# A change to a kernel

A Trainium2 kernel in raw Bass. Each change is traced through the code before it is run; then its result is given, and at the end why.

## The inputs

From the reference program:

~~~python
D_MODEL = 1024
BATCH = 1
SEQ = 512
DEPTH = 1
MEM_LEN = 256
HG_HEADS = 4
HG_KEY_DIM = 128
HG_VAL_DIM = 128
HG_KW = HG_HEADS * HG_KEY_DIM
HG_VW = HG_HEADS * HG_VAL_DIM
HG_CHUNK = 64
ATT_Q_HEADS = 8
ATT_KV_HEADS = 2
ATT_GROUP = ATT_Q_HEADS // ATT_KV_HEADS
ATT_HEAD_DIM = 64
ATT_QW = ATT_Q_HEADS * ATT_HEAD_DIM
ATT_KVW = ATT_KV_HEADS * ATT_HEAD_DIM
WINDOW = 128
ATT_BLOCK = 128
ROPE_THETA = 500000.0
ROT_DIM = ATT_HEAD_DIM // 4
MEM_HEADS = 4
MEM_HEAD_DIM = D_MODEL // MEM_HEADS
D_FF = 2816
CONV_WIDTH = 3
NORM_EPS = 1e-6
IN_SPLITS = (HG_KW, HG_KW, HG_KW, HG_VW, HG_VW, ATT_QW, ATT_KVW, ATT_KVW, D_MODEL, D_MODEL)
IN_COLS = sum(IN_SPLITS)
SPLIT_IDX = [int(c) for c in np.cumsum(IN_SPLITS)[:-1]]
DEPTH_2 = 2
N_EVEN = (DEPTH_2 + 1) // 2
N_ODD = DEPTH_2 // 2
POOL_WINDOWS = (2, 4, 8, 16)
POOL_GROUPS = len(POOL_WINDOWS)
POOL_DIM = D_MODEL // 2
POOL_GROUP_DIM = POOL_DIM // POOL_GROUPS
MLA_HEADS = 8
QK_NOPE_DIM = D_MODEL // 16
Q_BLOCK = 128
def setup_inputs(seed=0):
    out = dict(first_inputs(seed))
    for name, value in second_inputs(seed + 1).items():
        if name != "x":
            out[name + "_2"] = value
    return out
def setup_inputs(seed=0):
    import zlib
    import numpy as np
    out = dict(_drawn_inputs(seed))
    spreads = {}
    factors = {'norm_mix': 3.517,
     'hg_norm': 5.359,
     'attn_sink': 64.0,
     'norm_mem': 8.0,
     'norm_mem_kv': 8.0,
     'norm_ffn': 2.682,
     'conv_b': 7.71,
     'a_q_a_norm_2': 8.0,
     'a_kv_a_norm_2': 5.766,
     'a_q_head_norm_2': 8.0,
     'a_k_head_norm_2': 8.0,
     'ffn2_norm_2': 7.688,
     'a_pool_scale_2': 7.448}
    for name, (base, spread) in spreads.items():
        noise = np.random.default_rng([zlib.crc32(name.encode()), seed]).standard_normal(out[name].shape)
        drawn = base * np.exp(spread * noise) if base else spread * noise
        out[name] = __import__('jax').numpy.asarray(drawn.astype(out[name].dtype))
    for name, factor in factors.items():
        out[name] = (out[name] * factor).astype(out[name].dtype)
    return out
~~~

## The kernel

This version passes the check below. Parts that the changes do not touch are left out, as marked.

~~~python
from contextlib import ExitStack
import numpy as np
import concourse.bass as bass
from concourse import mybir
F32 = mybir.dt.float32
F32R = mybir.dt.float32r
U8 = mybir.dt.uint8
I32 = mybir.dt.int32
ALU = mybir.AluOpType
ACT = mybir.ActivationFunctionType
AX = mybir.AxisListType
P = 128
S = 512
D = 1024
KT = D // P
MEM = 256
FF = 2816
FT = FF // P
HEADS = 4
HK = 128
BLK = S // P
WIN_HEADS, WIN_KV, WIN_D = 8, 2, 64
WIN_TILES = WIN_HEADS // 2
MEM_HEADS, MEM_D = 4, 256
MLA_HEADS, MLA_NOPE, MLA_ROPE, MLA_V = 8, 64, 32, 64
MLA_QK = MLA_NOPE + MLA_ROPE
Q_LORA, KV_LORA, POOL = 384, 256, 512
# ... lines 28 to 31 left out
PHASES = [
# ... lines 33 to 36 left out
    ("a_in", 5, 10), ("mla", 3, 20), ("a_out", 4, 8),
# ... lines 38 to 42 left out
C0, T0 = {}, {}
_c = _t = 0
for _name, _n, _m in PHASES:
    C0[_name], T0[_name] = _c, _t
    _c, _t = _c + _n, _t + _m
CHUNKS = _c
RESIDUALS = ["mix_out", "mem_o", "down0", "down1", "a_out", "down2", "down3", "c_out", "down4"]
R0 = {name: KT * i for i, name in enumerate(RESIDUALS)}
N0 = {name: i for i, name in enumerate(RESIDUALS)}
COL = {}
_at = 0
for _name, _n in [("norm_mix", 8), ("norm_mem", 8), ("norm_mem_kv", 8), ("norm_ffn", 8), ("final_norm", 8),
                  ("ffn1_0", 8), ("ffn1_1", 8), ("mix_0", 8), ("mix_1", 8), ("ffn2_0", 8), ("ffn2_1", 8),
                  ("hg_norm", 4), ("conv_b", 22), ("conv_w0", 22), ("conv_w1", 22), ("conv_w2", 22),
                  ("q_a_norm", 3), ("kv_a_norm", 2), ("q_head", 1), ("k_head", 1), ("k_rope", 1), ("eps_qk", 1), ("pool_scale", 4),
                  ("cc_w0", 8), ("cc_w1", 8), ("cc_w2", 8), ("sink", 8), ("lb0", 8), ("lb1", 8),
                  ("inv_freq", 1), ("rot_sign", 1), ("eps", 1), ("eps_sq", 1), ("both", 8), ("root", 8)]:
    COL[_name] = _at
    _at += _n
# ... lines 62 to 68 stand in the diff
NCONST = _at
def row(tensor, i):
    if isinstance(i, int):
        return tensor[:, i, :]
# ... lines 73 to 77 left out
def free(ap, offset, dims):
    return bass.AP(tensor=ap.tensor, offset=ap.offset + offset, ap=[ap.ap[0]] + dims)
def build(nc, stream, x_in, mem_in, pos_in, par_in, const_in, out):
    ctx = ExitStack()
    with ctx:
# ... lines 83 to 88 left out
        def place(name, offset, shape, dt=F32):
            return nc.alloc_sbuf_tensor_at(name, shape, dt, offset=offset)
# ... lines 91 to 94 left out
        def hid(tile):
            return HID + TILE * tile
# ... lines 97 to 107 left out
        par = place("par", take(4 * NPAR), [P, NPAR])
        const2 = place("const2", take(4 * 2 * P), [P, 2 * P])
        ident, ones = const2[:, 0:P], const2[:, P:2 * P]
# ... lines 111 to 133 left out
        KC = [sq, ssum]
        A = [place(f"A{e}", hid(40) if e == 0 else TMP, [P, BLK, S]) for e in range(2)]
# ... lines 136 to 143 left out
        band, perm1 = wa_const[:, 0:384], wa_const[:, 384:512]
# ... lines 145 to 176 left out
        lat = place("lat", hid(5), [P, 6, S])
# ... lines 178 to 181 left out
        pl_hi = place("pl_hi", hid(21), [P, 4, S], F32R)
        pl_lo = place("pl_lo", hid(25), [P, 4, S], F32R)
        win = place("win", hid(36), [P, 7, PAD + S])
# ... lines 185 to 199 stand in the diff
        l_pT = [place(f"l_pT{e}", hid(14 + 3 * e), [P, 3, S]) for e in range(2)]
        o_t = [place(f"o_t{e}", hid(6 + e), [P, BLK, P]) for e in range(2)]
        cc_hi = place("cc_hi", hid(0), [P, KT, S], F32R)
# ... lines 203 to 207 left out
        ps = nc.alloc_psum_tensor("ps", [P, 8, S], F32)
# ... lines 209 to 213 left out
        acc_evac = sem("acc_evac")
# ... lines 215 to 247 left out
        rope2_landed, lat_sq, lat_stat, lat_std, lat_recip, lat_n, lat_hi_ready, lat_ready = (
            sem("rope2_landed"), sem("lat_sq"), sem("lat_stat"), sem("lat_std"), sem("lat_recip"), sem("lat_n"), sem("lat_hi_ready"), sem("lat_ready"))
        u_pad, pool_step, pl_hi_ready, pl_ready, mla_tile, cat0_hi, cat0_ready = (
            sem("u_pad"), sem("pool_step"), sem("pl_hi_ready"), sem("pl_ready"), sem("mla_tile"), sem("cat0_hi"), sem("cat0_ready"))
        mla_const, t5_ready, kr_sum, kr_copied = sem("mla_const"), sem("t5_ready"), sem("kr_sum"), sem("kr_copied")
        hd_sq, hd_stat, hd_std, hd_rstd = sem("hd_sq"), sem("hd_stat"), sem("hd_std"), sem("hd_rstd")
        rq_turned = sem("rq_turned")
        hd_rhi_ready, hd_rsplit, la_spread, la_norm = sem("hd_rhi_ready"), sem("hd_rsplit"), sem("la_spread"), sem("la_norm")
# ... lines 256 to 261 left out
        def pc(name, i, n=1):
            k = COL[name] + i
            return par[:, k:k + n] if isinstance(k, int) else par[:, bass.ds(k, n)]
        def cc(name, n):
            return const_in[:, CCOL[name]:CCOL[name] + n]
        UPS = {f"up{i}": i for i in range(5)}
        FOLLOWED = {
            "mix_out": "norm_mem", "mem_o": "norm_ffn", "down0": "both", "down1": "mix_0",
            "a_out": "ffn2_0", "down2": "ffn1_1", "down3": "mix_1", "c_out": "ffn2_1", "down4": None}
        SCALE = {"mix_out": 1.0, "mem_o": 1.0, "down0": 1.0, "down1": 0.5, "a_out": 1.0, "down2": 0.5, "down3": 0.5,
                 "c_out": 1.0, "down4": 0.5}
        XR0, _n = {}, 0
        for name in RESIDUALS:
            XR0[name] = KT + _n
            _n += KT if FOLLOWED[name] else 0
        STATS = ["mix_out", "mem_o", "down0", "renorm", "down1", "a_out", "down2", "down3", "c_out"]
        NS0 = {name: 1 + i for i, name in enumerate(STATS)}
        MLA_LAST = [7, 12, 19]
        def mla_done(engine, i):
            if i in MLA_LAST:
                engine.wait_ge(chunk_done, C0["mla"] + MLA_LAST.index(i) + 1)
# ... lines 283 to 288 stand in the diff
        TURNED_OF = {b: range(max(b - 1, 0), min(b + 2, BLK)) for b in range(BLK)}
        WINDOW_BANKS = [[2, 3, 4], [0, 1, 5]]
        WINDOW_AT = {1: (0, 0), 2: (1, 0), 0: (2, 0), 3: (2, 2 * P)}
# ... lines 292 to 314 left out
        def _(sp):
            def load(c, slot):
                src = stream[c] if isinstance(c, int) else stream[bass.ds(c, 1)].rearrange("a p n -> p (a n)")
                sp.dma_start(stage[slot][:, :], src).then_inc(landed[slot], 16)
# ... lines 319 to 336 left out
        def _(act):
            def split_hi(c):
# ... lines 339 to 345 left out
                act.activation(w_hi[slot][:, :], stage[slot][:, :], ACT.Copy).then_inc(hi_ready, 1)
            def stat(n, bias_scale=1.0 / D):
                act.wait_ge(stat_done, n + 1)
                act.activation(ssum[:, :], ps[:, 4, :], ACT.Sqrt, bias=pc("eps", 0), scale=bias_scale).then_inc(std_ready, 1)
            def residual(name):
                r0, t0, c0 = XR0[name], T0[name], C0[name]
                gain = FOLLOWED[name]
                per = 6 if name.startswith("down") else 2
                def step(it):
                    for pair in range(2):
                        for k in range(per // 2):
                            split_hi((c0 + 2 + pair * (per // 2) + k, it * per))
                        for e in range(2):
                            m = 2 * pair + e
                            if gain:
                                act.wait_ge(acc_evac, it * 4 + t0 + m + 1)
                                act.activation(row(x_hi, it * 4 + m), row(h, it * 4 + m), ACT.Copy,
                                               scale=pc(gain, it * 4 + m)).then_inc(x_hi_ready, 1)
                            if name == "down0":
                                act.wait_ge(both_ss, past(it * 4 + m))
                                act.activation(sq_b[:, e, :], row(h, it * 4 + m), ACT.Square,
                                               scale=pc("root", it * 4 + m)).then_inc(both_sq, 1)
# ... lines 368 to 372 left out
            def up(name):
                c0, t0, f0, conv = C0[name], T0[name], FT * UPS[name], name == "up0"
                def step(it):
                    split_hi((c0 + 2, it * 2))
                    for e in range(2):
# ... lines 378 to 380 left out
                        else:
                            act.wait_ge(acc_evac, it * 4 + t0 + e + 1)
                            act.activation(gate_b[:, e, 1:1 + S], gate_b[:, e, 1:1 + S], ACT.Silu).then_inc(silu_ready, 1)
                    split_hi((c0 + 3, it * 2))
                    for e in range(2):
                        act.wait_ge(prod_ready, it * 2 + f0 + e + 1)
                        act.activation(row(f_hi, it * 2 + e), up_b[:, e, :], ACT.Copy).then_inc(f_hi_ready, 1)
                walk(act, FT // 2, step)
            act.dma_start(par[:, :], par_in).then_inc(par_landed, 16)
            act.dma_start(const2[:, :], const_in[:, 0:2 * P]).then_inc(par_landed, 16)
            def first_piece(c, i):
                at = slice(i * S, (i + 1) * S)
                act.activation(w_hi[c][:, at], stage[c][:, at], ACT.Copy).then_inc(hi_ready if i == 3 else first_hi, 1)
# ... lines 394 to 482 left out
            def exponentials(v):
                j, p = v // 2, v % 2
                act.wait_ge(wa_max, 2 * v + 2)
                for n in range(BLK):
                    b, c = WINDOW_AT[n]
                    w = len(WINDOW_OF[n]) * P
                    act.activation(w_s[p][:, b, c:c + w], ps[:, WINDOW_BANKS[p][b], c:c + w], ACT.Exp,
                                   bias=small[:, 4 * p + n:4 * p + n + 1], accum_out=small[:, 8 + 4 * p + n:9 + 4 * p + n])
                act.activation(small[:, 16 + 4 * p:20 + 4 * p], small[:, 4 * p:4 * p + 4], ACT.Exp,
                               bias=pc("sink", j + 4 * p)).then_inc(wa_exp, 1)
            def turned(v):
                p = v % 2
                act.wait_ge(wa_turned, v + 1)
                act.activation(w_pT[p][:, 2, :], ps[:, WINDOW_BANKS[p][2], :], ACT.Copy).then_inc(wa_pT_act, 1)
            def out_hi(j):
                act.wait_ge(wa_back, j + 1)
                act.activation(att_hi[:, j, :], ps[:, 7, :], ACT.Copy).then_inc(wa_hi, 1)
# ... lines 500 to 503 left out
            act.activation(va[:, :, :], ps[:, 7, :].rearrange("p (a n) -> p a n", a=BLK), ACT.Copy).then_inc(va_ready, 1)
# ... lines 505 to 513 left out
            def mem_rounded(a, b):
                for k in range(a, b):
                    act.wait_ge(mem_n, k + 1)
                    act.activation(mem_hi[:, k, :], mem_t[:, k % 2, :], ACT.Copy).then_inc(mem_hi_ready, 1)
            c0 = C0["merge"]
            for j in range(4):
                split_hi((c0 + 2 + j, 0))
                for e in range(2):
                    act.wait_ge(mrg_sum, 2 * j + e + 1)
                    act.activation(mrg_hi[:, 2 * j + e, :], gates(j)[1][:, e, :], ACT.Copy).then_inc(mrg_hi_ready, 1)
# ... lines 524 to 527 left out
            act.activation(mem_r, ps[:, 5, 0:MEM], ACT.Sqrt, bias=pc("eps", 0), scale=1.0 / D).then_inc(mem_std, 1)
            mem_rounded(0, KT)
            residual("mix_out")
            def mem_chunks(name, to):
                c0, t0, n0 = C0[name], T0[name], 0 if name == "mem_k" else 4
                def step(it):
                    for j in range(2):
# ... lines 535 to 537 left out
                        act.activation(to(it * 2 + j), ps[:, b:b + 2, 0:MEM], ACT.Copy).then_inc(mem_kv, 1)
# ... lines 539 to 543 left out
            def q_rounded(u):
# ... lines 545 to 547 left out
                act.activation(qm_hi[u % 2][:, :, :], qm[:, :, :], ACT.Copy).then_inc(qm_hi_ready, 1)
            def exponentials(u):
                e = u % 2
                act.wait_ge(ma_max, u * 2 + 2)
                for n in range(BLK):
                    ins = act.activation(m_p[e][:, n, :], ps[:, 4 + n // 2, (n % 2) * MEM:(n % 2 + 1) * MEM], ACT.Exp,
                                         bias=small[:, 4 * e + n:4 * e + n + 1], scale=MEM_D ** -0.5,
                                         accum_out=small[:, 8 + 4 * e + n:9 + 4 * e + n])
                ins.then_inc(ma_exp, 1)
            def divided(u):
# ... lines 558 to 560 left out
                for n in range(BLK):
                    ins = act.activation(m_p[e][:, n, :], m_p[e][:, n, :], ACT.Copy, scale=small[:, 24 + 4 * e + n:25 + 4 * e + n])
# ... lines 563 to 568 left out
            for u in range(MEM_HEADS):
                more = u + 1 < MEM_HEADS
                act.wait_ge(ma_turned, u + 1)
                act.activation(pm_hi[:, :, :], ps[:, 6:8, :], ACT.Copy).then_inc(pm_hi_ready, 1)
# ... lines 573 to 577 left out
                act.activation(mo_hi[:, 2 * u:2 * u + 2, :], ps[:, 6:8, :], ACT.Copy).then_inc(ma_hi, 1)
# ... lines 579 to 586 left out
            act.wait_ge(stat_done, NS0["down0"] + 1)
            act.activation(both_sum, ps[:, 5, :], ACT.Sqrt, bias=pc("eps_sq", 0), scale=1.0 / D).then_inc(std_ready, 1)
            up("up1")
            stat(NS0["renorm"])
# ... lines 591 to 597 stand in the diff
            split_hi((c0 + 2, 0))
            split_hi((c0 + 3, 0))
            act.wait_ge(rope2_landed, 48)
# ... lines 601 to 615 stand in the diff
                               scale=1.0 / (Q_LORA if i == 0 else KV_LORA)).then_inc(lat_std, 1)
            split_hi((c0 + 5, 0))
            for n, i in enumerate((3, 4, 0, 1, 2)):
                act.wait_ge(lat_n, n + 1)
                act.activation(lat_hi[:, i, :], lat[:, i, :], ACT.Copy).then_inc(lat_hi_ready, 1)
# ... lines 621 to 652 stand in the diff
                act.wait_ge(la_max, 2 * v + 2)
                for n in range(BLK):
                    b, c = CAUSAL_AT[n + 1]
                    w = (n + 1) * P
                    ins = act.activation(l_p[e][:, b, c:c + w], ps[:, 3 * e + b, c:c + w], ACT.Exp, bias=small[:, 4 * e + n:4 * e + n + 1],
                                         scale=rq[:, 8 * n + v:8 * n + v + 1], accum_out=small[:, 8 + 4 * e + n:9 + 4 * e + n])
                ins.then_inc(la_exp, 1)
            def turned(v):
                e = v % 2
                act.wait_ge(la_turned, v + 1)
                act.activation(l_pT[e][:, 1, :], ps[:, 3 * e + 1, :], ACT.Copy).then_inc(la_pT_act, 1)
            def out_hi(pair):
                act.wait_ge(la_back, pair + 1)
                act.activation(cat_hi[1][:, pair, :], ps[:, 7, :], ACT.Copy).then_inc(la_hi, 1)
            exponentials(0)
            for v in range(MLA_HEADS):
                turned(v)
                if v + 1 < MLA_HEADS:
# ... lines 671 to 673 left out
                if 1 <= v < 5:
                    act.activation(cat_hi[0][:, v - 1, :], u_p[:, v - 1, PAD:PAD + S], ACT.Copy).then_inc(cat0_hi, 1)
# ... lines 676 to 687 left out
            def conv_mix(it):
                for j in range(2):
                    for k in range(3):
                        split_hi((c0 + 2 + 3 * j + k, it * 6))
                    for e in range(2):
                        act.wait_ge(cz_ready, it * 4 + 2 * j + e + 1)
                        act.activation(row(cc_hi, it * 4 + 2 * j + e), cv[:, e, :], ACT.Copy).then_inc(cc_hi_ready, 1)
# ... lines 695 to 700 left out
        def _(dve):
            for at_start in (rec_ready, mo_ready, mrg_ready, f_ready):
                dve.sem_inc(at_start, 1)
            def split_lo(c):
# ... lines 705 to 709 left out
                dve.tensor_tensor(w_lo[slot][:, :], stage[slot][:, :], w_hi[slot][:, :].bitcast(F32),
                                  ALU.subtract).then_inc(lo_ready, 1)
            def norm_rstd(n):
                dve.wait_ge(std_ready, n + 1)
                dve.reciprocal(rstd[:, :], ssum[:, :]).then_inc(rstd_ready, 1)
                dve.wait_ge(rstd_ready, n + 1)
            def residual(name):
                r0, t0, c0, n0 = XR0[name], T0[name], C0[name], N0[name]
                gain, scale = FOLLOWED[name], SCALE[name]
                per = 6 if name.startswith("down") else 2
                def step(it):
                    for pair in range(2):
# ... lines 722 to 726 left out
                        for e in range(2):
# ... lines 728 to 731 left out
                            dve.scalar_tensor_tensor(hm, ps[:, (t0 + m) % 4, :], scale, hm, ALU.mult, ALU.add).then_inc(acc_evac, 1)
                        split_lo((last + 2, it * per))
                        for e in range(2):
                            m = 2 * pair + e
                            if gain:
                                dve.wait_ge(x_hi_ready, it * 4 + (r0 + m + 1))
                                dve.scalar_tensor_tensor(row(x_lo, it * 4 + m), row(h, it * 4 + m), pc(gain, it * 4 + m),
                                                         row(x_hi, it * 4 + m).bitcast(F32), ALU.mult, ALU.subtract).then_inc(x_ready, 1)
# ... lines 740 to 744 left out
            def up(name):
                c0, t0, f0, conv = C0[name], T0[name], FT * UPS[name], name == "up0"
                def step(it):
                    dve.wait_ge(chunk_done, it * 2 + (c0 + 1))
                    for e in range(2):
                        dve.tensor_tensor(gate_b[:, e, 1:1 + S], ps[:, (t0 + e) % 4, :], rstd[:, :], ALU.mult).then_inc(acc_evac, 1)
# ... lines 751 to 804 left out
            c0, t0 = C0["qf"], T0["qf"]
# ... lines 806 to 993 left out
            t0 = T0["kv_a"]
# ... lines 995 to 1028 left out
            c0, t0 = C0["merge"], T0["merge"]
# ... lines 1030 to 1056 left out
            def mem_chunks(name, to, hi):
                c0, t0, n0 = C0[name], T0[name], 0 if name == "mem_k" else 4
# ... lines 1059 to 1088 left out
            def denominators(u):
                e = u % 2
                dve.wait_ge(ma_exp, u + 1)
                dve.reciprocal(small[:, 24 + 4 * e:28 + 4 * e], small[:, 8 + 4 * e:12 + 4 * e]).then_inc(ma_den, 1)
# ... lines 1093 to 1098 left out
            for u in range(MEM_HEADS):
# ... lines 1100 to 1103 left out
                dve.tensor_tensor(pm_lo[:, :, :], ps[:, 6:8, :], pm_hi[:, :, :].bitcast(F32), ALU.subtract).then_inc(ma_pT, 1)
# ... lines 1105 to 1109 left out
                for d in range(2):
                    dve.tensor_tensor(mo_lo[:, 2 * u + d, :], ps[:, 6 + d, :], mo_hi[:, 2 * u + d, :].bitcast(F32),
                                      ALU.subtract).then_inc(mo_ready, 1)
# ... lines 1113 to 1123 left out
            dve.reciprocal(rstd[:, :], both_sum).then_inc(rstd_ready, 1)
# ... lines 1125 to 1127 left out
            dve.reciprocal(sq[:, :], ssum[:, :]).then_inc(rstd_ready, 1)
            residual("down1")
            norm_rstd(NS0["down1"])
            c0, t0 = C0["a_in"], T0["a_in"]
            def a_in(j, split=True):
                dve.wait_ge(chunk_done, c0 + j + 1)
                for e in range(2):
                    i = 2 * j + e
                    target = lat[:, i, :] if i < 6 else u_p[:, i - 6, PAD:PAD + S]
                    dve.tensor_tensor(target, ps[:, (t0 + i) % 4, :], rstd[:, :], ALU.mult).then_inc(acc_evac, 1)
# ... lines 1138 to 1141 left out
            dve.wait_ge(rope2_landed, 48)
            dve.wait_ge(acc_evac, t0 + 6)
            dve.scalar_tensor_tensor(t5[:, :], lat[:, 5, :], pc("k_rope", 0), rope[:, :], ALU.mult, ALU.mult).then_inc(t5_ready, 1)
            a_in(3)
            def lat_normed(n, i):
                gain = pc("q_a_norm", i) if i < 3 else pc("kv_a_norm", i - 3)
                dve.scalar_tensor_tensor(lat[:, i, :], lat[:, i, :], gain, lat_r[:, 0 if i < 3 else 1, :], ALU.mult, ALU.mult).then_inc(lat_n, 1)
            def lat_rest(n, i):
                dve.wait_ge(lat_hi_ready, n + 1)
                dve.tensor_tensor(lat_lo[:, i, :], lat[:, i, :], lat_hi[:, i, :].bitcast(F32), ALU.subtract).then_inc(lat_ready, 1)
            dve.wait_ge(lat_std, 1)
            dve.reciprocal(lat_r[:, 1, :], lat_r[:, 1, :]).then_inc(lat_recip, 1)
# ... lines 1154 to 1157 left out
            dve.reciprocal(lat_r[:, 0, :], lat_r[:, 0, :]).then_inc(lat_recip, 1)
# ... lines 1159 to 1163 left out
            a_in(4, False)
            for i in range(3):
                lat_rest(2 + i, i)
            t0 = T0["mla"]
            def mla_evac(i):
                if i < 4:
                    dve.wait_ge(hd_sq, 2 + i)
                elif 8 <= i < 16:
                    dve.wait_ge(hd_sq, i - 2)
                else:
                    mla_done(dve, i)
                src = ps[:, (t0 + i) % 4, :]
                if i < 4:
                    ins = dve.tensor_copy(k_h[0:MLA_NOPE, 2 * i, :], src[0:MLA_NOPE])
                elif i < 8:
                    ins = dve.tensor_copy(v_mla[:, i - 4, :], src)
                elif i < 16:
                    ins = dve.scalar_tensor_tensor(q_h[:, i - 8, :], src, pc("q_head", 0), rope[:, :], ALU.mult, ALU.mult)
                else:
                    ins = dve.tensor_scalar(u_p[:, i - 16, PAD:PAD + S], src, pc("pool_scale", i - 16), None, ALU.mult)
                ins.then_inc(acc_evac, 1)
            def key_normed(v):
                dve.wait_ge(la_spread, v + 1)
                if v == 0:
                    dve.wait_ge(kr_copied, 1)
                dve.scalar_tensor_tensor(k_h[:, v, :], k_h[:, v, :], pc("k_head", 0), ps[:, 6 + v % 2, :], ALU.mult, ALU.mult).then_inc(la_norm, 1)
            for i in range(7):
                mla_evac(i)
# ... lines 1192 to 1204 stand in the diff
                for v in SPREAD_AT[i]:
                    key_normed(v)
                if i == 6:
                    for g in range(4):
                        dve.wait_ge(pl_hi_ready, g + 1)
                        dve.tensor_tensor(pl_lo[:, g, :], u_p[:, g, PAD:PAD + S], pl_hi[:, g, :].bitcast(F32), ALU.subtract).then_inc(pl_ready, 1)
# ... lines 1211 to 1217 stand in the diff
            def maxima(v):
                e = v % 2
                mx, nm, _, _ = cols(e)
                for bank, blocks in enumerate(SCORE_BANKS):
# ... lines 1222 to 1226 left out
                if v == 0:
                    dve.wait_ge(hd_rstd, 2)
                dve.wait_ge(la_max, 2 * v + 1)
                dve.scalar_tensor_tensor(nm, mx, -1.0, free(rq, v, [[MLA_HEADS, BLK]]), ALU.mult, ALU.mult).then_inc(la_max, 1)
            def denominators(v):
# ... lines 1232 to 1235 left out
                dve.reciprocal(rd, d4).then_inc(la_den, 1)
# ... lines 1237 to 1241 left out
            def out_divided(v):
# ... lines 1243 to 1246 left out
                dve.tensor_tensor(o_t[v // 2 % 2][:, :, half:half + MLA_V], ps[:, 6, :].rearrange("p (a n) -> p a n", a=BLK)[:, :, half:half + MLA_V],
                                  free(rd, 0, [[1, BLK], [0, MLA_V]]), ALU.mult).then_inc(la_ot, 1)
            def out_lo(pair):
                dve.wait_ge(la_hi, pair + 1)
                dve.tensor_tensor(cat_lo[1][:, pair, :], ps[:, 7, :], cat_hi[1][:, pair, :].bitcast(F32), ALU.subtract).then_inc(cat1_ready, 1)
            maxima(0)
            maxima(1)
            for v in range(MLA_HEADS):
                denominators(v)
                turned(v)
                if 2 <= v < 6:
                    dve.wait_ge(cat0_hi, v - 1)
                    dve.tensor_tensor(cat_lo[0][:, v - 2, :], u_p[:, v - 2, PAD:PAD + S], cat_hi[0][:, v - 2, :].bitcast(F32), ALU.subtract).then_inc(cat0_ready, 1)
# ... lines 1260 to 1281 left out
            def conv_taps(it, j):
                for e in range(2):
# ... lines 1284 to 1286 left out
                    dve.tensor_scalar(y, u[:, 2:2 + S], pc("cc_w2", f), None, ALU.mult).then_inc(cv_step, 1)
                    dve.wait_ge(cv_step, it * 12 + (6 * j + 3 * e + 1))
                    dve.scalar_tensor_tensor(y, u[:, 1:1 + S], pc("cc_w1", f), y, ALU.mult, ALU.add).then_inc(cv_step, 1)
                    dve.wait_ge(cv_step, it * 12 + (6 * j + 3 * e + 2))
                    dve.scalar_tensor_tensor(y, u[:, 0:S], pc("cc_w0", f), y, ALU.mult, ALU.add).then_inc(cv_step, 1)
            def conv_mix(it):
                for j in range(2):
# ... lines 1294 to 1301 left out
                    for e in range(2):
                        f = it * 4 + 2 * j + e
                        dve.wait_ge(cc_hi_ready, it * 4 + 2 * j + e + 1)
                        dve.tensor_tensor(row(cc_lo, f), cv[:, e, :], row(cc_hi, f).bitcast(F32), ALU.subtract).then_inc(cc_ready, 1)
# ... lines 1306 to 1311 left out
        def _(pool):
            def sums(name):
# ... lines 1314 to 1321 left out
                def own(m):
# ... lines 1323 to 1338 left out
            def up(name):
                t0, f0 = T0[name], FT * UPS[name]
                def step(it):
                    for e in range(2):
                        pool.wait_ge(silu_ready, it * 2 + (f0 + e + 1))
                        pool.wait_ge(acc_evac, it * 4 + (t0 + 2 + e + 1))
# ... lines 1345 to 1350 left out
            def ls_copies(it):
# ... lines 1352 to 1354 left out
                for level in range(1, 9):
                    for e in range(2):
                        w, nb, base, pitch, _ = ls_level(it, level, e)
                        q4 = free(QQ[e][:, :, :], 0, [[2 * w, nb], [S + w, 2], [1, w]])
                        tq = free(base, 1, [[2, nb], [pitch - 1, 2], [0, w]])
# ... lines 1360 to 1371 left out
            acc, square = ssum[:, 0:MEM], sq[:, 0:MEM]
            pool.wait_ge(mem_landed, 16)
            pool.tensor_tensor(acc, mem_raw[:, 0, :], mem_raw[:, 0, :], ALU.mult).then_inc(mem_sq_ready, 1)
            for k in range(1, KT):
                pool.wait_ge(mem_sq_ready, 2 * k - 1)
                pool.tensor_tensor(square, mem_raw[:, k, :], mem_raw[:, k, :], ALU.mult).then_inc(mem_sq_ready, 1)
                pool.wait_ge(mem_sq_ready, 2 * k)
                pool.tensor_tensor(acc, acc, square, ALU.add).then_inc(mem_sq_ready, 1)
# ... lines 1380 to 1385 left out
            for m in range(KT):
                pool.tensor_scalar(h[:, m, :], h[:, m, :], pc("final_norm", m), None, ALU.mult).then_inc(renormed, 1)
# ... lines 1388 to 1391 left out
            pool.wait_ge(renormed, 2 * KT)
            sums("down1")
            pool.wait_ge(chunk_done, C0["a_in"])
# ... lines 1395 to 1403 stand in the diff
                    return u_p[:, g, cut]
                n = slice(g.start, g.stop) if i % 2 else slice(g.start + 3, g.stop + 3)
                return win[:, n, cut]
# ... lines 1407 to 1411 left out
            pool.wait_ge(rope2_landed, 48)
# ... lines 1413 to 1416 left out
            for g in range(4):
# ... lines 1418 to 1420 left out
                pool.tensor_tensor(u, b, u, ALU.subtract).then_inc(pool_step, 1)
# ... lines 1422 to 1441 left out
        def _(pe):
# ... lines 1443 to 1473 left out
            def stat(n):
                pe.wait_ge(ss_ready, 9 * n)
                pe.matmul(ps[:, 4, :], ones, ssum[:, :], start=True, stop=True).then_inc(stat_done, 1)
            def both():
                pe.wait_ge(both_ss, KT + 2)
                pe.matmul(ps[:, 5, :], ones, both_sum, start=True, stop=True).then_inc(stat_done, 1)
            def linear(name, x, ready=None, n=None, before=None, width=S):
                c0, t0 = C0[name], T0[name]
# ... lines 1482 to 1493 left out
            def down(name):
                c0, t0, f0 = C0[name], T0[name], FT * UPS["up" + name[4:]]
# ... lines 1496 to 1543 left out
            def ls_heads(it):
# ... lines 1545 to 1548 left out
                for level in range(LEVELS):
                    w = 1 << (level - 1) if level else 0
                    for e in range(2):
# ... lines 1552 to 1563 left out
                        if level < 8:
                            for b in range(BLK):
                                if level == 0:
                                    lhs, rhs = A[e][:, 3, b * P:(b + 1) * P], A[e][:, 2, b * P:(b + 1) * P]
                                else:
                                    dims = [[2 * w, P // (2 * w)], [S + w, 2], [1, w]]
                                    lhs, rhs = KC[e][:, b * P:(b + 1) * P], free(qq, b * P, dims)
# ... lines 1571 to 1718 left out
            for i in range(2, len(BRANCHES)):
                branch(i)
                if i == 2:
                    pe.wait_ge(mem_sq_ready, 2 * KT - 1)
                    pe.matmul(ps[:, 5, 0:MEM], ones, ssum[:, 0:MEM], start=True, stop=True).then_inc(mem_stat, 1)
# ... lines 1724 to 1796 left out
            c, t = C0["a_in"], T0["a_in"]
# ... lines 1798 to 1804 left out
            for n, i in enumerate((3, 4, 0, 1, 2)):
                pe.wait_ge(lat_sq, 5 if n == 1 else max(i + 1, 4))
                mm = pe.matmul(ps[:, 5 if i < 3 else 6, :], ones, lat_q2[:, i, :], start=(i in (0, 3)), stop=(i in (2, 4)))
                if i in (2, 4):
                    mm.then_inc(lat_stat, 1)
            x_tiles(3, 4, KT)
            x_tiles(4, 0, 4)
            pe.wait_ge(rope2_landed, 48)
# ... lines 1813 to 1825 stand in the diff
                chunk = c + sum(i > m for m in MLA_LAST)
                begin(chunk, t + i, 1)
                bank = (t + i) % 4
                if i < 4:
                    if i == 0:
                        pe.wait_ge(lat_ready, 2)
# ... lines 1832 to 1834 left out
                elif i < 8:
# ... lines 1836 to 1839 left out
                elif i < 16:
                    if i == 8:
                        pe.wait_ge(lat_ready, 5)
# ... lines 1843 to 1847 left out
                    mm = products(ps[:, bank, :], w_at(chunk, 9 * P + (i - 16) * P, P), (pl_hi[:, i - 16, :], pl_lo[:, i - 16, :]), True, True)
                mm.then_inc(chunk_done if i in MLA_LAST else mla_tile, 1)
            def spread(v):
# ... lines 1851 to 1859 stand in the diff
            for i in range(2):
# ... lines 1861 to 1881 stand in the diff
                if v >= 2:
                    pe.wait_ge(la_pT, v - 1)
                    pe.wait_ge(la_pT_act, v - 1)
                else:
                    pe.wait_ge(acc_evac, T0["a_out"] - 1 + e)
                for blocks in SCORE_BANKS:
                    for n in blocks:
# ... lines 1889 to 1891 left out
                        mm = pe.matmul(ps[:, 3 * e + b, at_col + n * P:at_col + w], ident_r[:, :], causal_r[:, :], start=False, stop=True)
                    mm.then_inc(la_scores, 1)
            def turn(v):
                e = v % 2
                pe.wait_ge(la_exp, v + 1)
                for kb in range(BLK):
                    to, to_col = CAUSAL_AT[BLK - kb]
                    for n in range(kb, BLK):
                        b, at_col = CAUSAL_AT[n + 1]
                        mm = pe.transpose(ps[:, 3 * e + to, to_col + (n - kb) * P:to_col + (n - kb + 1) * P],
                                          l_p[e][:, b, at_col + kb * P:at_col + (kb + 1) * P], ident)
# ... lines 1903 to 1916 left out
            def back(pair):
# ... lines 1918 to 1920 left out
                for n in range(BLK):
                    mm = pe.transpose(ps[:, 7, n * P:(n + 1) * P], o_t[pair % 2][:, n, :], ident)
# ... lines 1923 to 2028 left out
def _params(a):
    par = np.zeros((P, NPAR), np.float32)
    def put(name, cols):
        par[:cols.shape[0], COL[name]:COL[name] + cols.shape[1]] = cols
# ... lines 2033 to 2045 left out
    put("k_head", np.concatenate([a["a_k_head_norm_2"][0][:MLA_NOPE], np.ones(P - MLA_NOPE, np.float32)])[:, None])
    put("k_rope", a["a_k_head_norm_2"][0][_ROTARY][:, None])
    put("eps_qk", np.full((P, 1), MLA_QK * EPS, np.float32))
# ... lines 2049 to 2058 left out
    put("eps", np.full((P, 1), EPS, np.float32))
    put("eps_sq", np.full((P, 1), EPS * EPS, np.float32))
    return par
def _constants():
    c = np.zeros((P, NCONST), np.float32)
    i, j = np.arange(P)[:, None], np.arange(P)[None, :]
    def put(name, a):
        c[:a.shape[0], CCOL[name]:CCOL[name] + a.shape[1]] = a
    put("ident", np.eye(P))
    put("ones", np.ones((P, P)))
    band = np.zeros((P, BLK, 384))
    key = np.arange(384)[None, :] - P
    for n in range(BLK):
        ok = (np.abs(i - key) <= P) & (key + n * P >= 0) & (key + n * P < S)
        band[:, n] = np.where(ok, 0.0, NEG)
    put("band", band[:, 1])
    half = WIN_D // 8
    d = np.arange(P) % WIN_D
    partner = np.where(d < half, np.arange(P) + half, np.where(d < 2 * half, np.arange(P) - half, -1))
# ... lines 2078 to 2088 stand in the diff
    cos, sin = np.cos(ang).T, np.sin(ang).T
    put("rope", np.concatenate([np.ones((MLA_NOPE, S)), cos, cos, -sin, sin]))
    count = np.stack([1.0 / np.minimum(np.arange(1, S + 1), 2 << g) for g in range(4)])
    put("levels", _level_masks().reshape(P, -1))
# ... lines 2093 to 2117 left out
~~~

## The check

Each version is built for the chip and then run in the instruction-level simulator with its race detector on. The run must end, and the outputs must be finite and agree with the reference within bounds. A version can fail by a data race, a semaphore race, a deadlock, NaN or inf, wrong values, a read of memory that it has not written, or a refusal by the build. The simulator fills memory that was never written with NaN and refuses most reads of bytes that still belong to an earlier tile.

## Change 1, to the kernel above

~~~diff
--- before.py
+++ after.py
@@ -62,7 +62,7 @@
 NPAR = _at
 CCOL = {}
 _at = 0
-for _name, _n in [("ident", P), ("ones", P), ("band", 384), ("perm1", P), ("causal", P), ("twice", P), ("sel", 48),
+for _name, _n in [("ident", P), ("ones", P), ("band", 384), ("perm1", P), ("causal", P), ("twice", P), ("sel", 224),
                   ("rope", S), ("count", 4 * S), ("levels", 7 * P)]:
     CCOL[_name] = _at
     _at += _n
@@ -185,15 +185,15 @@
         cnt = place("cnt", TMP, [P, 4, S])
         v_mla = place("v_mla", hid(29), [P, BLK, MLA_HEADS * MLA_V])
         t5 = place("t5", hid(31), [P, S])
-        pc2 = place("pc2", hid(33), [P, 2 * P + 48])
-        causal, twice, sel = pc2[:, 0:P], pc2[:, P:2 * P], pc2[:, 2 * P:2 * P + 48]
+        pc2 = place("pc2", hid(33), [P, 2 * P + 224])
+        causal, twice, sel = pc2[:, 0:P], pc2[:, P:2 * P], pc2[:, 2 * P:2 * P + 224]
         rope = place("rope", ROPE, [P, S])
         ident_r, causal_r = place("ident_r", ROPE + TILE, [P, P], F32R), place("causal_r", ROPE + TILE + 4 * P, [P, P], F32R)
         cat_hi = [place("cat_hi0", hid(36), [P, 4, S], F32R), place("cat_hi1", hid(20), [P, 4, S], F32R)]
         cat_lo = [place("cat_lo0", hid(40), [P, 4, S], F32R), place("cat_lo1", hid(25), [P, 4, S], F32R)]
         q_h = place("q_h", XH_AT, [P, MLA_HEADS, S])
         k_h = place("k_h", XL_AT, [P, MLA_HEADS, S])
-        hd_q = [place(f"hd_q{e}", hid(34 + e), [P, S]) for e in range(2)]
+        hd_q = [place(f"hd_q{e}", hid(tile), [P, S]) for e, tile in enumerate((34, 35, 8, 9))]
         hd_r, rq = sq, rstd[:, 0:4 * MLA_HEADS]
         hd_rhi, hd_rlo = place("hd_rhi", hid(5), [P, S], F32R), place("hd_rlo", hid(6), [P, S], F32R)
         l_p = [place(f"l_p{e}", hid(8 + 3 * e), [P, 3, S]) for e in range(2)]
@@ -283,6 +283,7 @@
             else:
                 engine.wait_ge(mla_tile, i + 1 - sum(m < i for m in MLA_LAST))
         SCORE_BANKS = [[3], [2, 0], [1]]
+        KEY_SQUARE = [0, 2, 3, 1]
         SPREAD_AT = {2: [0, 1], 3: [2, 3], 4: [4], 5: [5], 6: [6], 7: [7]}
         CAUSAL_AT = {4: (0, 0), 3: (1, 0), 1: (1, 3 * P), 2: (2, 0)}
         TURNED_AT = {0: (2, 0), 1: (0, 0), 2: (1, 0), 3: (2, 2 * P)}
@@ -591,7 +592,7 @@
             residual("down1")
             act.wait_ge(chunk_done, C0["a_in"])
             act.dma_start(rope[:, :], cc("rope", S)).then_inc(rope2_landed, 16)
-            act.dma_start(pc2[:, :], const_in[:, CCOL["causal"]:CCOL["causal"] + 2 * P + 48]).then_inc(rope2_landed, 16)
+            act.dma_start(pc2[:, :], const_in[:, CCOL["causal"]:CCOL["causal"] + 2 * P + 224]).then_inc(rope2_landed, 16)
             act.dma_start(cnt[:, :, :], cc("count", 4 * S).rearrange("p (a n) -> p a n", a=4)).then_inc(rope2_landed, 16)
             stat(NS0["down1"])
             c0, t0 = C0["a_in"], T0["mla"]
@@ -601,15 +602,15 @@
             act.activation(ident_r[:, :], ident, ACT.Copy).then_inc(mla_const, 1)
             act.activation(causal_r[:, :], causal, ACT.Copy).then_inc(mla_const, 1)
             split_hi((c0 + 4, 0))
-            def square(n, src):
-                if n >= 2:
-                    act.wait_ge(hd_stat, n - 1)
-                act.activation(hd_q[n % 2][:, :], src, ACT.Square).then_inc(hd_sq, 1)
+            def head_square(i):
+                mla_done(act, 8 + i)
+                act.wait_ge(hd_stat, 2 + i // 4)
+                act.activation(hd_q[i % 4][:, :], ps[:, (t0 + 8 + i) % 4, :], ACT.Square).then_inc(hd_sq, 1)
             for i in (0, 1, 2, 3, 4):
                 act.wait_ge(acc_evac, T0["a_in"] + i + 1)
                 act.activation(lat_q2[:, i, :], lat[:, i, :], ACT.Square).then_inc(lat_sq, 1)
             act.wait_ge(acc_evac, T0["a_in"] + 6)
-            square(0, lat[:, 5, :])
+            act.activation(hd_q[1][:, :], lat[:, 5, :], ACT.Square).then_inc(hd_sq, 1)
             for i in (1, 0):
                 act.wait_ge(lat_stat, 2 - i)
                 act.activation(lat_r[:, i, :], ps[:, 5 + i, :], ACT.Sqrt, bias=pc("eps", 0),
@@ -621,32 +622,29 @@
             for i in range(4):
                 mla_done(act, i)
                 src = ps[:, (t0 + i) % 4, :]
-                if i:
-                    act.wait_ge(hd_stat, i)
-                act.activation(hd_q[(1 + i) % 2][:, :], src, ACT.Square)
+                if i == 3:
+                    act.wait_ge(hd_stat, 1)
+                act.activation(hd_q[KEY_SQUARE[i]][:, :], src, ACT.Square)
                 act.activation(k_h[0:MLA_NOPE, 2 * i + 1, :], src[MLA_NOPE:2 * MLA_NOPE], ACT.Copy).then_inc(hd_sq, 1)
                 if i == 1:
                     split_hi((c0 + 6, 0))
             act.wait_ge(kr_sum, 1)
             act.activation(k_h[MLA_NOPE:P, :, :], free(ps[MLA_NOPE:P, 5, :], 0, [[0, MLA_HEADS], [1, S]]), ACT.Copy).then_inc(kr_copied, 1)
-            act.wait_ge(hd_stat, 5)
-            act.activation(hd_r[0:8, :], ps[0:8, 4, :], ACT.Sqrt, bias=par[0:8, COL["eps"]:COL["eps"] + 1], scale=1.0 / MLA_QK).then_inc(hd_std, 1)
+            act.wait_ge(hd_stat, 2)
+            act.activation(hd_r[:, :], ps[:, 4, :], ACT.Sqrt, bias=pc("eps", 0), scale=1.0 / MLA_QK).then_inc(hd_std, 1)
             split_hi((c0 + 7, 0))
-            mla_done(act, 8)
-            square(5, ps[:, (t0 + 8) % 4, :])
+            head_square(0)
             act.wait_ge(hd_rstd, 1)
-            act.wait_ge(u_pad, 3)
-            act.activation(hd_rhi[0:8, :], hd_r[0:8, :], ACT.Copy).then_inc(hd_rhi_ready, 1)
+            act.activation(hd_rhi[:, :], hd_r[:, :], ACT.Copy).then_inc(hd_rhi_ready, 1)
             for i in range(1, 8):
-                mla_done(act, 8 + i)
-                square(5 + i, ps[:, (t0 + 8 + i) % 4, :])
+                head_square(i)
                 if i == 6:
                     for g in range(4):
                         act.wait_ge(pool_step, 8 + g + 1)
                         act.activation(pl_hi[:, g, :], u_p[:, g, PAD:PAD + S], ACT.Copy).then_inc(pl_hi_ready, 1)
-            act.wait_ge(hd_stat, 13)
+            act.wait_ge(hd_stat, 4)
             act.wait_ge(hd_rsplit, 1)
-            act.activation(hd_r[0:8, :], ps[0:8, 5, :], ACT.Sqrt, bias=par[0:8, COL["eps_qk"]:COL["eps_qk"] + 1]).then_inc(hd_std, 1)
+            act.activation(hd_r[:, :], ps[:, 5, :], ACT.Sqrt, bias=pc("eps_qk", 0)).then_inc(hd_std, 1)
             split_hi((c0 + 8, 0))
             def exponentials(v):
                 e = v % 2
@@ -1192,13 +1190,13 @@
                 if i == 1:
                     split_lo((c0 + 6, 0))
             dve.wait_ge(hd_std, 1)
-            dve.reciprocal(hd_r[0:8, :], hd_r[0:8, :]).then_inc(hd_rstd, 1)
+            dve.reciprocal(hd_r[:, :], hd_r[:, :]).then_inc(hd_rstd, 1)
             mla_evac(7)
             split_lo((C0["mla"] + 2, 0))
             mla_evac(8)
             dve.wait_ge(hd_rstd, 1)
             dve.wait_ge(hd_rhi_ready, 1)
-            dve.tensor_tensor(hd_rlo[0:8, :], hd_r[0:8, :], hd_rhi[0:8, :].bitcast(F32), ALU.subtract).then_inc(hd_rsplit, 1)
+            dve.tensor_tensor(hd_rlo[:, :], hd_r[:, :], hd_rhi[:, :].bitcast(F32), ALU.subtract).then_inc(hd_rsplit, 1)
             mla_evac(9)
             for i in range(2, 8):
                 mla_evac(8 + i)
@@ -1211,7 +1209,7 @@
             for i in range(16, 20):
                 mla_evac(i)
             dve.wait_ge(rq_turned, 1)
-            dve.reciprocal(rq, ps[:, 6, 0:4 * MLA_HEADS]).then_inc(hd_rstd, 1)
+            dve.reciprocal(rq.rearrange("p (n m g) -> p n m g", n=BLK, m=2), free(ps[:, 6, :], 0, [[P, BLK], [1, 2], [32, 4]])).then_inc(hd_rstd, 1)
             def cols(e):
                 return (small[:, 56 + 4 * e:60 + 4 * e], small[:, 4 * e:4 * e + 4], small[:, 8 + 4 * e:12 + 4 * e],
                         small[:, 24 + 4 * e:28 + 4 * e])
@@ -1395,9 +1393,6 @@
             pool.memset(u_p[:, :, 0:PAD], 0.0)
             pool.memset(win[:, :, 0:PAD], 0.0).then_inc(u_pad, 1)
             pool.wait_ge(u_pad, 1)
-            pool.wait_ge(lat_ready, 5)
-            pool.memset(hd_rhi[:, :].bitcast(F32), 0.0).then_inc(u_pad, 1)
-            pool.memset(hd_rlo[:, :].bitcast(F32), 0.0).then_inc(u_pad, 1)
             def window(i, g, shift=0):
                 cut = slice(PAD - shift, PAD + S - shift)
                 if i == 0:
@@ -1813,13 +1808,20 @@
             pe.wait_ge(t5_ready, 1)
             pe.wait_ge(lat_std, 2)
             pe.matmul(ps[:, 5, :], twice, t5[:, :], start=True, stop=True).then_inc(kr_sum, 1)
-            def square_sum(n):
-                pe.wait_ge(hd_sq, n + 1)
-                if n == 5:
+            pe.wait_ge(hd_sq, 1)
+            pe.matmul(ps[:, 4, :], sel[:, 0:P], hd_q[1][:, :], start=True, stop=False).then_inc(hd_stat, 1)
+            def key_sums():
+                pe.wait_ge(hd_sq, 5)
+                for g in range(4):
+                    mm = pe.matmul(ps[32 * g:32 * g + 32, 4, :], sel[:, P:P + 32], hd_q[KEY_SQUARE[g]][:, :], start=False, stop=True)
+                mm.then_inc(hd_stat, 1)
+            def query_sums(m):
+                pe.wait_ge(hd_sq, 9 + 4 * m)
+                if m == 0:
                     pe.wait_ge(kr_copied, 1)
-                lhs = sel[:, 16:24] if n == 0 else sel[:, 8 - 2 * n:16 - 2 * n] if n < 5 else sel[:, 45 - n:53 - n]
-                pe.matmul(ps[0:8, 4 if n < 5 else 5, :], lhs, hd_q[n % 2][:, :], start=(n in (0, 5)), stop=(n in (4, 12))).then_inc(hd_stat, 1)
-            square_sum(0)
+                for g in range(4):
+                    mm = pe.matmul(ps[32 * g:32 * g + 32, 5, :], sel[:, P + 32 + 32 * m:P + 64 + 32 * m], hd_q[g][:, :], start=(m == 0), stop=(m == 1))
+                mm.then_inc(hd_stat, 1)
             x_tiles(4, 4, KT)
             c, t = C0["mla"], T0["mla"]
             def mla_out(i):
@@ -1851,9 +1853,9 @@
                 if v == 0:
                     pe.wait_ge(hd_rsplit, 1)
                     pe.wait_ge(mla_const, 2)
-                else:
-                    pe.wait_ge(la_norm, max(v - 1, 1))
-                own = free(ident_r[:, :], v, [[0, P]])
+                elif v > 1:
+                    pe.wait_ge(la_norm, v - 1)
+                own = free(ident_r[:, :], 32 * (v // 2) + v % 2, [[0, P]])
                 out_ap = ps[:, 6 + v % 2, :]
                 pe.matmul(out_ap, own, hd_rhi[:, :], start=True, stop=False)
                 pe.matmul(out_ap, own, hd_rlo[:, :], start=False, stop=True).then_inc(la_spread, 1)
@@ -1861,21 +1863,23 @@
                 mla_out(i)
             for i in range(2, 6):
                 mla_out(i)
-                square_sum(i - 1)
+            key_sums()
             for i in range(6, 9):
                 mla_out(i)
             for i in range(1, 8):
                 mla_out(8 + i)
-                square_sum(4 + i)
+                if i == 5:
+                    query_sums(0)
                 for v in SPREAD_AT.get(i, []):
                     spread(v)
-            square_sum(12)
             for i in range(16, 20):
                 mla_out(i)
+                if i == 17:
+                    query_sums(1)
             pe.wait_ge(la_norm, MLA_HEADS)
             pe.wait_ge(hd_std, 2)
             for n in range(BLK):
-                mm = pe.transpose(ps[:, 6, 8 * n:8 * n + 8], hd_r[0:8, n * P:(n + 1) * P], ident[0:8, 0:8])
+                mm = pe.transpose(ps[:, 6, n * P:(n + 1) * P], hd_r[:, n * P:(n + 1) * P], ident)
             mm.then_inc(rq_turned, 1)
             def scores(v):
                 e = v % 2
@@ -2078,11 +2082,13 @@
     put("perm1", (i == partner[None, :]).astype(np.float32))
     put("causal", np.where(j <= i, 0.0, NEG))
     put("twice", ((i >= MLA_NOPE) & (j >= MLA_NOPE) & (i % MLA_ROPE == j % MLA_ROPE)).astype(np.float32))
-    sel = np.zeros((P, 48))
-    sel[:MLA_NOPE, 6] = 1.0
-    sel[MLA_NOPE:, 7] = 1.0
-    sel[MLA_NOPE:MLA_QK, 16:24] = 1.0
-    sel[:MLA_QK, 40] = 1.0
+    sel = np.zeros((P, 224))
+    for g in range(4):
+        sel[MLA_NOPE:MLA_QK, 32 * g:32 * g + 2] = 1.0
+    sel[:MLA_NOPE, P] = 1.0
+    sel[MLA_NOPE:, P + 1] = 1.0
+    sel[:MLA_QK, P + 32] = 1.0
+    sel[:MLA_QK, P + 65] = 1.0
     put("sel", sel)
     freq = np.float32(10000.0) ** (-np.arange(0, MLA_ROPE, 2, dtype=np.float32) / np.float32(MLA_ROPE))
     ang = np.arange(S, dtype=np.float32)[:, None] * freq[None, :]
~~~

### Trace

1. Hunks in order.
- CCOL "sel" grows from 48 to 224 columns.
- pc2 at hid(33) grows to 480 columns, and hd_q becomes four tiles at hid(34), hid(35), hid(8), hid(9).
- KEY_SQUARE = [0, 2, 3, 1] is new.
- The pc2 DMA is 480 columns wide.
- ACT: the rope-key square goes to hd_q[1], key squares to hd_q[KEY_SQUARE[i]], query squares to hd_q[i % 4]. hd_stat waits are renumbered, and hd_r and hd_rhi use 128 partitions.
- - DVE: reciprocal and hd_rlo cover 128 partitions, and rq is written from bank 6, read through a permuted access pattern.
- Pool: a lat_ready wait and two memsets go.
- PE: grouped sums in banks 4 and 5, spread column 32*(v//2)+v%2, full transposes into bank 6.
- `_constants`: a new sel.

2. Space and constants. pc2 takes 480*4 = 1920 bytes. A [P, S] fp32 tile is 2048 bytes and hid steps by one TILE, so hd_q0 at hid(34) is not reached. The DMA starts at CCOL["causal"] and covers causal, twice and sel, which are adjacent: 128+128+224 = 480. Later offsets derive from the same table. PE waits rope2_landed 48 before reading sel.

3. What lies under hid(8) and hid(9)? lat starts at hid(5) with 6 rows, so hid(8) is lat[:,3] and hid(9) is lat[:,4]. Does a key square overwrite them too early? Key 1 writes hd_q[2] and key 2 writes hd_q[3], each after `mla_done(act, i)`. PE's tile 0 has `pe.wait_ge(lat_ready, 2)`, and the order (3, 4, 0, 1, 2) makes those two counts the remainders of rows 3 and 4, the last DVE reads. ACT's own reads came before. The count on mla_tile therefore orders the overwrite. l_p0 later covers hid(8..10). ACT writes it only after waiting hd_stat 4, after which PE has read every square.

4. hd_q[1] at hid(35) is now written earlier, by the rope-key square. Its first overwrite is key 3, behind `if i == 3: act.wait_ge(hd_stat, 1)`, and the PE matmul that reads it gives that 1. The placements of lat_q2, lat_r and lat_hi are left out, so overlap with hid(35) cannot be checked. Among the printed places v_mla ends at hid(32) and win begins at hid(36).

5. Did the Pool removal drop an ordering? hd_rhi is at hid(5) and hd_rlo at hid(6), which are lat[:,0] and lat[:,1]. ACT's hd_rhi write follows `head_square(0)`, hence `mla_done(act, 8)`. PE tile 8 has `pe.wait_ge(lat_ready, 5)`, so the lat reads are over. DVE's hd_rlo write waits hd_rhi_ready. The memsets filled rows 8..127, and both tensors are now written on all 128 rows. u_pad reaches 1 now. The printed waits on it are `pool.wait_ge(u_pad, 1)` only; the ACT wait for 3 is removed. Pool's lat_ready wait also came after DVE's a_in(4), which fills u_p. The Pool wait before its first u_p read may be in lines 1407 to 1411, left out.

6. Semaphore counts. hd_sq: 1 rope key, 2..5 keys, 6..13 queries. hd_stat: 1 rope key, 2 key_sums, 3 query_sums(0), 4 query_sums(1). key_sums waits 5. query_sums waits 9 and 13, so head_square 0..3 and 4..7 are done. DVE tile i<4 waits 2+i, and tile 8 waits 6, tile 15 waits 13. These agree.

7. Could the cycle through head_square(4) deadlock? It waits hd_stat 3, which PE gives after tile 13. Tile 13 reuses tile 9's bank, and DVE's tile 9 needs hd_sq 7 from head_square(1). Before it, PE runs spread(4), needing la_norm 3. DVE reaches key_normed(2) and key_normed(3) after tile 11, whose hd_sq 9 comes from head_square(3). None of these needs hd_stat 3. DVE's tile 12 then waits hd_sq 10, freed by query_sums(0). spread(5) needs la_norm 4, already given. spread(6) needs 5, from key_normed(4) after tile 12.

8. First and last parts of the same queue. Key 3 needs tile 3 and hd_stat 1, both before key_sums. Tile 5 needs evacuation 1, hd_sq 3. ACT waits hd_stat 2 before split_hi(c0+7). PE passes key_sums without needing that split, since tiles up to 12 use mla chunks 0 and 1. At the end, tile 16 needs the pl values. ACT makes pl_hi after head_square(6) and DVE makes pl_lo after tile 14, all satisfiable before query_sums(1). Tile 17 needs evacuation 13 and so hd_sq 11. Nothing there depends on hd_stat 4. No cycle is found.

9. WAR on the squares: queries 0..3 wait 2, when the keys have been read. Queries 4..7 wait 3, when query_sums(0) has read all four. The final matmul's increment covers the four: the Trainium skill's TensorE page says matmuls complete in program order.

10. Accumulation in bank 4. The rope matmul has start=True over 128 output rows, setting all four quadrants. Each key matmul writes 32 rows at 32g with start=False and adds. In bank 5, m=0 has start=True on each quadrant. Does one start clear another's bits? The Trainium skill's PSUM page bounds the clear to the bank and the quadrants written, so each g clears only its own. m=1 then adds. Output starts 0/32/64/96 with M=32 are column tiles that the TensorE page allows, and lhs columns are 32 wide with K=128. Bank 5's previous value is read before kr_copied, which query_sums(0) awaits.

11. Values for keys. sel columns 32g and 32g+1 hold ones in rows 64..95, giving the rope sum to both rows. Column 128 covers rows 0..63 and column 129 rows 64..127, so head v lands on row 32*(v//2)+v%2. v=0 gives 0, v=5 gives 65, v=7 gives 97, as `own` selects. Unused rows sum to 0, and eps on all partitions makes sqrt 0.001 and reciprocal about 1000. Multiplied by ident zeros that is harmless and finite.

12. Values for queries. m=0 uses columns 160..191 with ones in 160, so row 32g. m=1 uses 192..223 with ones in 193, so row 32g+1. Head 4m+g is on row 32g+m. Query 5 (m=1, g=1) is row 33. The transpose puts it at n*128+33, and the pattern [[P,4],[1,2],[32,4]] reads n*128+m+32g into rq column 8n+4m+g = 8n+5. That matches `rq[:, 8 * n + v]`. Both sides have shape 128,4,2,4. eps_qk is filled on all partitions, and the pattern reads no idle row, so idle rows do not divide by zero.

13. Banks and spread. spread(1) loses its wait on la_norm but writes bank 7, while key_normed(0) reads bank 6. spread(2) waits 1 and spread(3) waits 2, the norm of the same bank's last user. Full transposes fill one bank, 4*128 fp32, after la_norm 8 and hd_std 2. hd_std 2 also ends ACT's read of bank 5 before scores reuse it. hd_r's second write waits hd_rsplit, after DVE's read.

14. Weighing. No printed line leads to a fault. The riskiest new access is the key square into hid(8)/hid(9) over lat rows 3 and 4, closed by `pe.wait_ge(lat_ready, 2)` with `mla_done(act, i)`. Remaining risk is the unseen placement near hid(35) and the unseen Pool wait before reading u_p. The forecast is a pass.

Verdict before the run: it passes the check (chance of passing: 83 in 100).

### Result

The version read memory that it had not written, or went out of bounds.

~~~text
RuntimeError: Attempt to read data for sbuf tensor u_p_133 (id: 90) accessed memory that's potentially conflicting with
  - f_hi_69 (line 90, 
~~~

## Trying a fix

Step 5 named it: the deleted `pool.wait_ge(lat_ready, 5)` also ordered Pool's reads of `u_p` after `a_in(4)`. The message, cut after `line 90,`, reports a `u_p_133` read (id 90) meeting bytes of the older `f_hi_69`; likely the left-out lines hold no substitute wait.

~~~diff
--- before.py
+++ after.py
@@ -1394,4 +1394,5 @@
             pool.memset(win[:, :, 0:PAD], 0.0).then_inc(u_pad, 1)
             pool.wait_ge(u_pad, 1)
+            pool.wait_ge(lat_ready, 5)
             def window(i, g, shift=0):
                 cut = slice(PAD - shift, PAD + S - shift)
~~~

DVE issues `a_in(4, False)` before the last three `lat_rest` calls, so `lat_ready` 5 follows all four `u_p` rows, exactly as in the passing kernel. Neither call depends on Pool's window sums, so no cycle arises, and no count changes; the memsets stay out. The remaining risk is a second fault hidden by this one, chiefly the earlier square into `hd_q[1]` or an unprinted overlap with hid(8) and hid(9). Chance of passing: 86 in 100.

The patched version passed the check.

The run confirms that restoring `pool.wait_ge(lat_ready, 5)` cures the fault; the patched version was not run on a chip. Pool's calls of `window` stand in left-out lines, so the "likely" was a guess; the wait is all that differs between the two versions, so the pass bears it out. The wait also holds Pool for the last three latent remainders, beyond the `u_p` evacuations, as it did before the change. The memsets stay out, since both tensors are now written on all 128 rows. The run does not test each hunk alone.

## Why change 1 failed

The rule about stale bytes is the checker's. The missing order is in the code: the Trainium skill's architecture overview says that engines synchronize only through semaphores. Before the change, Pool waited for `lat_ready` 5, which comes only after Vector has evacuated tiles 6 to 9 of `a_in`. `u_pad` is Pool's own count and `rope2_landed` counts DMAs, so neither gives that order. A chip could pool old `f_hi` bytes and give wrong values (not run).

The trace in hindsight. Step 5 came upon the fault and let it go. It saw that "Pool's lat_ready wait also came after DVE's a_in(4), which fills u_p", then supposed that a wait "may be in lines 1407 to 1411, left out". Step 14 listed this as remaining risk and still forecast a pass. Its "No printed line leads to a fault" and its choice of the key square as the riskiest access fall with step 5.

The printed code pointed the other way. The diff removes the only printed Pool wait tied to Vector's a_in writes, and `pool.wait_ge(chunk_done, C0["a_in"])` precedes the a_in work. The passing kernel needed no second wait there. Step 5 checked the removed wait mainly for the memsets beside it and, though it named Pool's first `u_p` read, found no printed wait that orders `u_p[:, g, cut]` and went on.

The counts of step 6, the `sel` columns of step 11 and the `rq` pattern of step 12 hold, and the patched version passes with them unchanged.

To carry over. When a change deletes a block together with its wait, list what the producer had read or written before that count, and every later access of those bytes by the waiting engine or by engines that wait on it in turn. Each such access that conflicts and is made by another engine than the producer's needs another wait, direct or through a chain, or a barrier, that orders it; if neither is printed, the order is not shown and must not be assumed.
